# A change to a kernel

A Trainium2 kernel in raw Bass. Each change is traced through the code before it is run; then its result is given, and at the end why.

## The inputs

From the reference program:

~~~python
D_MODEL = 1024
BATCH = 1
SEQ = 1024
DEPTH = 1
D_MIX = 2 * D_MODEL
D_CONV = D_MIX // 2
D_LRU = D_MIX - D_CONV
CONV_GROUPS = 8
LRU_HEADS = 8
LRU_HEAD_DIM = D_LRU // LRU_HEADS
CONV_KERNEL = 31
SHORT_CONV = 4
LRU_C = 8.0
D_IN = 3 * D_CONV + 2 * D_LRU
EPS = 1e-6
GRID_W = 64
CTX_LEN = 256
N_MIXERS = 2
M_HEADS = 4
M_DV = D_MODEL // M_HEADS
M_DK = M_DV // 2
M_CHUNK = 128
M_PROJ = 2 * M_HEADS * M_DK + 2 * M_HEADS * M_DV + 4 * M_HEADS
F_GROUPS = 8
F_GROUP_DIM = D_MODEL // F_GROUPS
FFN_DIM = 2816
CONV_W = 3
_drawn_inputs = setup_inputs
def setup_inputs(seed=0):
    out = dict(first_inputs(seed))
    for name, value in second_inputs(seed + 1).items():
        if name != "x":
            out[name + "_2"] = value
    return out
def setup_inputs(seed=0):
    import zlib
    import numpy as np
    out = dict(_drawn_inputs(seed))
    spreads = {}
    factors = {'dw_b': 3.961,
     'cln_b': 6.651,
     'pw2_b': 3.675,
     'br': 8.0,
     'bi': 5.924,
     'ffn_conv_b_2': 7.823}
    for name, (base, spread) in spreads.items():
        noise = np.random.default_rng([zlib.crc32(name.encode()), seed]).standard_normal(out[name].shape)
        drawn = base * np.exp(spread * noise) if base else spread * noise
        out[name] = __import__('jax').numpy.asarray(drawn.astype(out[name].dtype))
    for name, factor in factors.items():
        out[name] = (out[name] * factor).astype(out[name].dtype)
    return out
~~~

## The kernel

This version passes the check below. Parts that the changes do not touch are left out, as marked.

~~~python
from contextlib import ExitStack
import concourse.bass as bass
from concourse import mybir
F32 = mybir.dt.float32
F32R = mybir.dt.float32r
ALU = mybir.AluOpType
ACT = mybir.ActivationFunctionType
ds = bass.ds
P = 128
EPS = 1e-6
BIG = 1e30
GRID = 64
def block_pair_kernel(nc, A, out):
    x, ctx = A["x"][0], A["ctx_2"][0]
    SEQ, D = x.shape
    CTX = ctx.shape[0]
    KD = D // P
    NT = SEQ // P
    NC = CTX // P
    TAPS = A["dw_w"].shape[1]
# ... lines 21 to 23 left out
    HEADS, DK, DV = 4, P, D // 4
    ALL = CTX + SEQ
    NCH = ALL // P
    HQ = HEADS * DK
    MP = A["m_in_w_2"].shape[2]
    GATE_ROW = MP - 4 * HEADS
    LRU_C = 8.0
    LOG1P_TERMS = 9
    VW = DV + 1
# ... lines 33 to 42 left out
    proj_d = dram("proj_d", [MP, ALL])
    lf_d = dram("lf_d", [2 * HEADS, ALL])
    rows_d = dram("rows_d", [5 * 2 * HEADS, ALL])
    h_d = dram("h_d", [2, SEQ, D])
    act_d = dram("act_d", [FFN, SEQ])
    stage_rows, col, fill = [], {}, [0]
# ... lines 49 to 51 left out
        col[name] = fill[0]
# ... lines 53 to 73 left out
    with ExitStack() as ctxs:
        def sb(name, shape, dt=F32):
            return ctxs.enter_context(nc.sbuf_tensor(name, shape, dt))
# ... lines 77 to 80 left out
        def share(total, *events):
            at_count = 0
            for name, n in events:
                shared[name] = (total, at_count)
                at_count += n
        share("x_high", ("xh_L1", KD), ("xh_G1", KD), ("xh_G2", KD), ("xh_G3", KD), ("xh_c", KD), ("xh_r", NT), ("xh_G6", KD), ("xh_G7", KF))
        share("x_low", ("xl_L1", KD), ("xl_G1", KD), ("xl_G2", KD), ("xl_G3", KD), ("xl_c", KD), ("xl_Gx", KD), ("xl_r", NT), ("xl_G6", KD), ("xl_G7", KF))
# ... lines 88 to 103 stand in the diff
        XL = sb("XL", [P, KD, SEQ], F32R)
        XCH = sb("XCH", [P, KD, CTX], F32R)
        XCL = sb("XCL", [P, KD, CTX], F32R)
        raw = [sb(f"raw{s}", [P, KD, P]) for s in range(2)]
        wh = [sb(f"wh{s}", [P, KD, P], F32R) for s in range(2)]
        wl = [sb(f"wl{s}", [P, KD, P], F32R) for s in range(2)]
        B1 = sb("B1", [P, KD, SEQ])
        B2 = sb("B2", [P, KD, SEQ])
        VP = SEQ + 32
        LP = SEQ + 4
        SCR = sb("SCR", [P, VP + LP + 5 * SEQ])
# ... lines 115 to 117 left out
        ident = sb("ident", [P, P])
        avg = sb("avg", [P, P])
        mask = [sb(f"mask{d}", [P, P]) for d in range(2)]
        CA = sb("CA", [P, KD, 4])
        MOD = sb("MOD", [P, 3 * KD])
        ADA = sb("ADA", [P, 6 * KD, 2])
        SC = sb("SC", [P, 9, KD])
        eps = sb("eps", [P, 1])
        small = sb("small", [P, 6, 16])
        mprev = sb("mprev", [36, NCH])
        PJc = sb("PJc", [P, NJ])
# ... lines 129 to 135 stand in the diff
        T = [SCR[:, 0:SEQ], SCR[:, VP:VP + SEQ]] + [SCR[:, VP + LP + SEQ * n:VP + LP + SEQ * (n + 1)] for n in range(5)]
        LS = T[0][:, 0:5 * 2 * HEADS * ALL // P].rearrange("p (q w) -> p q w", q=5)
        b2 = B2[:].rearrange("p k t -> p (k t)")
        b1 = B1[:].rearrange("p k t -> p (k t)")
        ls_t, sg_t, vc_t, th_t, cs_t = (b2[:, n * D:(n + 1) * D] for n in range(3, 8))
        ada_t = b2[:, 0:3 * D].rearrange("p (k n) -> p k n", k=KD)
# ... lines 142 to 147 stand in the diff
            return PV[:, col[name]:col[name] + n]
        RF, RI, RB, RM, RZ, RO = (b2[0:36, ALL * n:ALL * (n + 1)] for n in range(6))
# ... lines 150 to 164 stand in the diff
        gates_in = ev("gate_weights_landed")
        class Product:
            unit, tile = 0, 0
# ... lines 168 to 175 left out
        GcG, Gc = Product(1), Product(3 * HQ // P)
        GxG, Gx = Product(1), Product(GATE_ROW // P)
        G5 = Product(KD)
# ... lines 179 to 184 left out
        class Chain:
            def __init__(self, eng, name):
                self.eng, self.sem, self.base, self.i, self.n, self.k = eng, ev(name), 0, 0, 0, 0
            def loop(self, i, n):
                self.base, self.i, self.n, self.k = self.base + self.k, i, n, 0
            def done(self, times):
                assert self.k == self.n, (self.k, self.n)
                self.base, self.i, self.n, self.k = self.base + self.n * times, 0, 0, 0
            def sig(self, ins):
                self.k += 1
                ins.then_inc(self.sem, 1)
            def wait(self, back=0):
                self.eng.wait_ge(self.sem, self.i * self.n + (self.base + self.k - back))
            def link(self, ins):
                self.sig(ins)
# ... lines 200 to 205 stand in the diff
            def unit(U, slot, src, kc=KD, counted=False):
                sp.wait_ge(lo_done, U + 1)
                if counted:
                    sp.sem_inc(ev("sp_passed"), 1)
                sp.dma_start(raw[slot][:, 0:kc, :], src).then_inc(landed[slot], 16)
            def token_load(i, s, src):
# ... lines 212 to 214 left out
                sp.dma_start(T[1 + s], src).then_inc(ev(f"tok_in{s}"), 16)
            for name in BEGIN_AT_ONE:
                sp.sem_inc(ev(name), 1)
            sp.wait_ge(*at("stage_zero", 1))
            for t, r, n, src in stage_rows:
                sp.dma_start(SCR[r:r + n, t * P:(t + 1) * P], src).then_inc(ev("stage_in"), 16)
# ... lines 221 to 236 left out
            def l1_unit(j, pos):
                U = 6 * j + pos
                slot = pos % 2
# ... lines 240 to 322 left out
            W = ALL // 16
# ... lines 324 to 330 left out
            sp.dma_start(RI[0:HEADS, :], proj_d[GATE_ROW:GATE_ROW + HEADS, :]).then_inc(ev("rows_in"), 16)
            sp.dma_start(UN[0][32:32 + HEADS, :], proj_d[GATE_ROW + 2 * HEADS:GATE_ROW + 3 * HEADS, :]).then_inc(ev("rows_in"), 16)
# ... lines 333 to 341 left out
            unit(Gx.U + Gx.n - 1, 1, cols_of(m_in_w, 0, KD, (Gx.n - 1) * P))
            unit(G5.U, 0, cols_of(m_out_w, 0, KD, 0))
            proj_store(Gx.n - 2 + Gc.n + 2, 0, (Gx.n - 2) * P, CTX, ALL)
# ... lines 345 to 389 stand in the diff
            unit(G5.U + KD - 1, 1, cols_of(m_out_w, 0, KD, (KD - 1) * P))
            unit(G6.U, 0, cols_of(up_w, 0, KD, FFN))
            for s in range(2):
                sp.wait_ge(*at(f"x2_out{s}", 16 * KD // 2))
            sp.wait_ge(*at("read_free", NT))
# ... lines 395 to 398 left out
            def act_store(j):
                sp.wait_ge(*at("act_sb", j + 1))
                sp.dma_start(act_d[ds(P * j, P), :], T[2]).then_inc(ev("act_out"), 16)
# ... lines 402 to 429 left out
        def _(pool):
            step = Chain(pool, "pool_step")
            tt = nc.gpsimd.tensor_tensor
# ... lines 433 to 504 left out
            with pool.Fori(0, KD // 2) as i:
                for s in range(2):
# ... lines 507 to 509 left out
                    tt(T[4], T[4], T[3], ALU.add).then_inc(ev("ssq_ok"), 1)
                    tt(T[6], T[6], T[5], ALU.add).then_inc(ev("ssq_ok"), 1)
            low_tiles(GcG)
# ... lines 513 to 530 stand in the diff
            nc.gpsimd.memset(T[5], 0.0).then_inc(ev("xssq_zero"), 1)
            with pool.Fori(0, KD // 2) as i:
                for s in range(2):
# ... lines 534 to 536 left out
                    tt(T[4], T[4], T[3], ALU.add).then_inc(ev("yssq_ok"), 1)
            low_tiles(G6)
            for g in range(len(down)):
                last = g == len(down) - 1
# ... lines 541 to 551 left out
        def _(act):
# ... lines 553 to 691 left out
            with act.Fori(0, KD // 2) as i:
                for s in range(2):
# ... lines 694 to 698 left out
                    f(T[3], x1, ACT.Square).then_inc(ev("sq1"), 1)
                    f(T[5], x1, ACT.Square, scale=pcol("final_g", t)).then_inc(ev("sq_ok"), 1)
# ... lines 701 to 703 left out
            for k in range(KD):
                f(XCH[:, k, :], cn[:, k, :], ACT.Identity, scale=SC[:, 4, k:k + 1], bias=ADA[:, k, 1:2]).then_inc(ev("xh_c"), 1)
            act.wait_ge(*at("stat1_ps2", 1))
# ... lines 707 to 723 stand in the diff
                    one(0, 0, g.U + 3, PS[g.T % 2], taken[g.T % 2], (g.U + 1, 0))
            proj_tiles(GcG, 0, CTX, lambda t: pcol("gate_b"))
            proj_tiles(Gc, 1, CTX, lambda t: pcol("m_in_b", t + HEADS))
            proj_tiles(GxG, 1 + Gc.n, SEQ, lambda t: pcol("gate_b"))
# ... lines 728 to 773 stand in the diff
                    t = 2 * i + s
                    b = (G5.T + s) % 2
                    act.wait_ge(unit_used, 2 * i + (G5.U + s + 3))
                    f(B1[:, ds(t, 1), :].rearrange("p a t -> p (a t)"), PS[b][:], ACT.Copy).then_inc(ev("y_sb"), 1)
                    act.wait_ge(*at("yssq_ok", t + 1))
                    f(T[3], PS[b][:], ACT.Square).then_inc(ev("ysq_ok"), 1)
                    act.wait_ge(*at("y_sb", t + 1))
                    act.wait_ge(*at("ysq_ok", t + 1))
                    act.sem_inc(taken[b], 1)
            act.wait_ge(*at("stat2_ps", 1))
            f(T[6], PS[2][:], ACT.Sqrt, bias=eps[:]).then_inc(ev("n2_sd"), 1)
# ... lines 785 to 838 left out
        def _(pe):
            mm = nc.tensor.matmul
# ... lines 841 to 874 left out
            def token(i, s, both=True):
# ... lines 876 to 883 left out
                for k in range(KD):
                    last = nc.tensor.transpose(PS[2 + s][:, k * P:(k + 1) * P], T[3 + s][:, k * P:(k + 1) * P], ident[:])
# ... lines 886 to 894 left out
            for q in range(6):
                pe.wait_ge(*at(f"mod_in{q % 2}", 16 * (q // 2 + 1)))
                w = B2[:, 4 * (q % 2):4 * (q % 2) + 4, :].rearrange("p a (b n) -> p (a b) n", n=4 * P)
                for c in range(4):
                    for k in range(KD):
                        last = mm(PS[3][:, 8 * q + 2 * c:8 * q + 2 * c + 2], w[:, k, c * P:(c + 1) * P], CA[:, k, 0:2],
                                  start=(k == 0), stop=(k == KD - 1))
                last.then_inc(ev("mod_used"), 1)
            def ada(j, half):
                pe.wait_ge(*at("ada_in", 32 * j + 16 * (half + 1)))
                for c in range(3):
                    for k in range(KD):
                        last = mm(PS[3][:, 512 * half + 2 * c:512 * half + 2 * c + 2], ada_t[:, k, c * P:(c + 1) * P], CA[:, k, 2:4],
# ... lines 908 to 910 left out
            with pe.Fori(0, KD) as j:
# ... lines 912 to 918 left out
                for c, ps in enumerate((PS[2], PS[3])):
                    for n, (W, Y) in enumerate(((wh[0], xsH), (wl[0], xsH), (wh[0], xsL))):
                        for h in range(0, SEQ, 512):
                            last = mm(ps[:, h:h + 512], W[:, c, :], Y[:, h:h + 512], start=(n == 0), stop=(n == 2))
# ... lines 923 to 942 left out
            pe.wait_ge(*at("ada_sb", KD))
# ... lines 944 to 951 left out
            pe.wait_ge(*at("xl_c", KD))
            for g in (GcG, Gc):
                tiles(g, X=(XCH, XCL), n=CTX)
# ... lines 955 to 1011 stand in the diff
            stat(PS[2], T[4], "stat2_ps")
            pe.wait_ge(*at("xssq_ok", KD))
            stat(PS[3], T[5], "stat3_ps")
# ... lines 1015 to 1022 left out
            for t in range(NT):
                if t >= 2:
                    pe.wait_ge(*at("fin_sb", t - 1))
                for k in range(KD):
                    last = nc.tensor.transpose(PS[t % 2][:, k * P:(k + 1) * P], B1[:, k, t * P:(t + 1) * P], ident[:])
                last.then_inc(ev("out_ps"), 1)
        @block.vector
        def _(dve):
# ... lines 1031 to 1191 left out
            def g3(t, s, i, ps, tk):
                row = B2[:, ds(t, 1), :].rearrange("p a t -> p (a t)")
# ... lines 1194 to 1251 left out
            for q in range(5):
                reverse(UN[q], RQ[q])
            dve.sem_inc(ev("rows_sb"), 1)
# ... lines 1255 to 1325 stand in the diff
            for k in range(KD):
                dve.wait_ge(*at("y_sb", KD))
                step.link(V.tensor_tensor(B1[:, k, :], B1[:, k, :], T[6], ALU.mult))
                dve.wait_ge(*at(f"x2_in{k % 2}", 16 * (k // 2 + 1)))
                stt(out=B2[:, k, :], in0=B1[:, k, :], scalar=SC[:, 6, k:k + 1], in1=T[k % 2], op0=ALU.mult, op1=ALU.add).then_inc(ev("x3_sb"), 1)
# ... lines 1331 to 1333 left out
            dve.sem_inc(ev("n2_done"), 1)
# ... lines 1335 to 1367 left out
            for g, (k0, kc) in enumerate(down):
# ... lines 1369 to 1372 left out
                def down_evac(t, s, i, ps, tk, g=g):
                    row = B1[:, ds(t, 1), :].rearrange("p a t -> p (a t)")
                    ins = V.tensor_copy(row, ps[:]) if g == 0 else V.tensor_tensor(row, ps[:], row, ALU.add)
# ... lines 1376 to 1404 left out
~~~

## The check

Each version is built for the chip and then run in the instruction-level simulator with its race detector on. The run must end, and the outputs must be finite and agree with the reference within bounds. A version can fail by a data race, a semaphore race, a deadlock, NaN or inf, wrong values, a read of memory that it has not written, or a refusal by the build. The simulator fills memory that was never written with NaN and refuses most reads of bytes that still belong to an earlier tile. The race detector takes semaphore waits and drains, with what follows from them, as order. Queue order serves between TensorE's matmuls and transposes, except in the row-tile case below; on another engine it does not order a compute instruction's write after an earlier compute instruction's read, whatever the distance. It also counts as data races, when nothing orders them, two engines on one PSUM bank and 32-partition quadrant, reads included; two matmuls from different row tiles of one tiling mode into one bank and quadrant; and two Pool instructions in which different Q7 cores both read or both write the same 16 partitions, the cores being counted from each operand's start partition. A wait on an engine's compute instruction covers its earlier compute instructions. Most reads of SBUF or PSUM bytes last written under another tensor's name are refused, padding included.

## Change 1, to the kernel above

~~~diff
--- before.py
+++ after.py
@@ -88,16 +88,20 @@
         share("dve_stage", *((n, 1) for n in ("stage_zero", "pv", "pj", "mod_ok", "sc_ok", "var_ok", "n1_ms", "x1_used", "lf_sb", "rows_sb", "rec_zero", "n2_done")))
         share("pe_stage", *((n, 1) for n in ("stage_ps", "mean_ps", "var_ps", "stat1_ps", "stat1_ps2", "stat2_ps", "stat3_ps", "stat4_ps")))
         share("act_stage", *((n, 1) for n in ("lam_e", "ln_sd", "n1_sd1", "n1_sd2", "f_e", "n2_sd", "n3_sd", "n4_sd")))
+        for a, b, n in (("xsh", "w_ok", KD), ("xsl", "va_ok", KD), ("i_ok", "kw_ok", KD), ("r_ok", "t_ps", KD), ("th_ok", "e_ok", KD),
+                        ("m2", "q2_ok", KD), ("mult_ok", "d_ok", KD), ("lx_sb", "s_ps", KD), ("ls_sb", "den_ps", KD), ("a_ok", "num_ps", KD),
+                        ("rms0", "gate_ok", NT // 2 + 1), ("rms1", "hs_ok", NT // 2 + 1)):
+            share(f"{a}_then_{b}", (a, n), (b, 0))
         share("pool_stage", ("msum_zero", 1), ("pads_zero", 2), ("xssq_zero", 1))
         def ev(name):
             name = shared.get(name, (name, 0))[0]
             if name not in sems:
                 sems[name] = sem(name)
             return sems[name]
-        BEGIN_AT_ONE = ("ada_used", "cs_free0", "cs_free1", "res_free0", "res_free1", "read_free", "msum_ok", "num_ps", "xs_ok",
+        BEGIN_AT_ONE = ("ada_used", "cs_free0", "cs_free1", "res_free0", "res_free1", "read_free", "msum_ok", "xs_ok",
                         "ri_ps", "lru_out", "lru_y", "vpad_ok", "cs_out", "proj_out0", "proj_out1", "h_out0", "h_out1",
                         "ffn_conv", "ffn_silu", "act_sb", "xT_sb0", "xT_sb1", "xnT_sb0", "xnT_sb1", "xnT_pe0", "xnT_pe1",
-                        "xT_out0", "xT_out1", "cs_sb", "ada_sb", "p_ok", "num_free", "yT_ok", "act_out", "bx")
+                        "xT_out0", "xT_out1", "cs_sb", "ada_sb", "p_ok", "num_free", "yT_free0", "yT_free1", "act_out", "bx", "rec_ok", "h_sb0", "h_sb1")
         def at(name, n):
             return ev(name), n + (1 if name in BEGIN_AT_ONE else shared.get(name, (name, 0))[1])
         XH = sb("XH", [P, KD, SEQ], F32R)
@@ -129,7 +133,7 @@
         PJd = sb("PJd", [P, NJ])
         PJa = sb("PJa", [P, NJ])
         lam4 = sb("lam4", [P, 4, KD])
-        cols = [sb(f"cols{d}", [P, 24]) for d in range(2)]
+        rec_t = [sb(f"rec{d}", [P, HEADS]) for d in range(2)]
         PS = [ctxs.enter_context(nc.psum_tensor(f"PS{b}", [P, SEQ], F32)) for b in range(4)]
         vpad = SCR[:, 0:VP]
         lxpad = SCR[:, VP:VP + LP]
@@ -142,6 +146,7 @@
         xsH = XCH[:].rearrange("p k t -> p (k t)")[:, 0:SEQ]
         xsL = XCL[:].rearrange("p k t -> p (k t)")[:, 0:SEQ]
         xs_t, r_t, i_t, a_t, msum_t = T[2:7]
+        HN = T[4:6]
         def pcol(name, k=0):
             return PV[:, ds(k + col[name], 1)]
         def pvec(name, n):
@@ -150,15 +155,33 @@
         UN = [b1[0:36, 2 * D + ALL * n:2 * D + ALL * (n + 1)] for n in range(4)] + [RB]
         RQ = [RI, RF, RO, RZ, RM]
         M = []
-        for flat in (b1, b2):
-            off, m = 0, {}
-            for name, n, k in (("q", HQ, HEADS), ("k", HQ, HEADS), ("v", D, D // P), ("M", HQ, HEADS), ("U", HQ, HEADS),
-                               ("kw", HQ, HEADS), ("va", HEADS * VW, HEADS), ("q2", HQ, HEADS), ("p", HQ, HEADS),
-                               ("h", D, HEADS), ("C", HEADS * VW, HEADS)):
-                m[name] = flat[:, off:off + n].rearrange("p (k n) -> p k n", k=k)
-                off += n
-            m["rows"] = flat[0:3 * HEADS, off:off + P]
+        for d, flat in enumerate((b1, b2)):
+            m = {}
+            def take(buf, off, *parts):
+                for name, n, k in parts:
+                    m[name] = buf[:, off:off + n].rearrange("p (k n) -> p k n", k=k)
+                    off += n
+                return off
+            loaded = [("q", HQ, HEADS), ("k", HQ, HEADS), ("v", D, D // P), ("U", HQ, HEADS), ("M", HQ, HEADS)]
+            n_loaded = sum(n for _, n, _ in loaded)
+            m["slots"] = []
+            for slot, (buf, off) in enumerate(((flat, 0), (SCR, d * n_loaded))):
+                end = take(buf, off, *loaded)
+                m["slots"].append({name: m[name] for name, _, _ in loaded} | {
+                    "qkv": buf[:, off:off + 2 * HQ + D].rearrange("p (k n) -> p k n", n=P),
+                    "kv": buf[:, off + HQ:off + 2 * HQ + D].rearrange("p (k n) -> p k n", n=P),
+                    "UM": buf[:, off + 2 * HQ + D:end].rearrange("p (k n) -> p k n", n=P)})
+            end = take(flat, n_loaded, ("kw", HQ, HEADS), ("va", HEADS * VW, HEADS), ("q2", HQ, HEADS), ("p", HQ, HEADS),
+                       ("h", D, HEADS), ("C", HEADS * VW, HEADS))
             M.append(m)
+        NCOL = 3 * 2 * HEADS
+        COLS = b1[:, end:end + NCH * NCOL].rearrange("p (c n) -> p c n", n=NCOL)
+        ECOL = b2[:, end:end + NCH * 4 * HEADS].rearrange("p (c n) -> p c n", n=4 * HEADS)
+        ROWS = b2[0:NCOL, n_loaded + HQ:n_loaded + HQ + ALL]
+        def chunk_of(n, d):
+            if isinstance(n, int):
+                return n if d == 0 else (NC - 1 - n if n < NC else NC + NCH - 1 - n)
+            return n if d == 0 else n * -1 + (NC + NCH - 1)
         landed = [sem("landed0"), sem("landed1")]
         hi_done, lo_done, unit_used = sem("hi_done"), sem("lo_done"), sem("unit_used")
         taken = [sem("psum_taken0"), sem("psum_taken1")]
@@ -200,6 +223,28 @@
                 self.wait()
         def bc(a, n):
             return a.rearrange("p (h o) -> p h o", o=1).to_broadcast([a.shape[0], a.shape[1], n])
+        def recurrence(eng, prepare, heads, step=None, steps=0):
+            def pair(k, at4, seq, seq_next, more=True):
+                nxt = at4 + 1
+                if more:
+                    prepare(k + nxt // 4, nxt % 4 // 2, nxt % 2, seq_next)
+                heads(k, at4 // 2, at4 % 2, seq)
+            assert NC == 2 and NT % 2 == 0
+            prepare(0, 0, 0, False)
+            for u in range(4):
+                pair(0, u, False, u == 3)
+            with eng.Fori(0, NT // 2 - 1) as i:
+                if step:
+                    step.loop(i, steps)
+                for u in range(4):
+                    pair(i + 1, u, True, True)
+            if step:
+                step.done(NT // 2 - 1)
+            for u in range(4):
+                pair(NCH // 2 - 1, u, True, True, u < 3)
+        def indices(k, slot, d):
+            n, x = 2 * k + slot, 4 * k + (2 * slot + d)
+            return n, x, n + -NC, x + -2 * NC
         block = ctxs.enter_context(nc.Block())
         @block.sync
         def _(sp):
@@ -345,45 +390,52 @@
             proj_store(Gx.n - 1 + Gc.n + 2, 1, (Gx.n - 1) * P, CTX, ALL)
             sp.wait_ge(*at("rows_sb", 1))
             for q, (f, b) in enumerate(zip(RQ, UN)):
-                sp.dma_start(rows_d[q * 2 * HEADS:q * 2 * HEADS + HEADS, :], f[0:HEADS, :]).then_inc(ev("rows_out"), 16)
-                sp.dma_start(rows_d[q * 2 * HEADS + HEADS:(q + 1) * 2 * HEADS, :], b[32:32 + HEADS, :]).then_inc(ev("rows_out"), 16)
+                for d, r in enumerate((f[0:HEADS, :], b[32:32 + HEADS, :])):
+                    row = (2 * q + d) * HEADS if q < 3 else NCOL + (2 * d + q - 3) * HEADS
+                    sp.dma_start(rows_d[row:row + HEADS, :], r).then_inc(ev("rows_out"), 16)
             sp.wait_ge(*at("rows_out", 16 * 10))
             for s in range(2):
                 sp.wait_ge(*at(f"proj_out{s}", 16 * (1 + (Gc.n + Gx.n) // 2)))
-            def chunk_load(n, d, c, first=False, outputs=True):
-                m = M[d]
-                if not first:
-                    sp.wait_ge(*at(f"chunk_free{d}", n))
-                def load(dst, src, name="chunk_in"):
-                    sp.dma_start(dst, src).then_inc(ev(f"{name}{d}"), 16)
-                for dst, r0, k in ((m["k"], HQ, HEADS), (m["v"], 2 * HQ, D // P)):
-                    load(dst, proj_d[r0:r0 + k * P, :].rearrange("(h p) t -> p h t", p=P)[:, :, ds(c, P)])
-                for q in range(3):
-                    r = q * 2 * HEADS + d * HEADS
-                    load(m["rows"][q * HEADS:(q + 1) * HEADS, :], rows_d[r:r + HEADS, ds(c, P)])
-                for q, dst in ((3, m["U"]), (4, m["M"])):
-                    r = q * 2 * HEADS + d * HEADS
-                    load(dst, rows_d[r:r + HEADS, ds(c, P)].rearrange("(o h) t -> o h t", o=1).to_broadcast([P, HEADS, P]))
-                if outputs:
-                    load(m["q"], proj_d[0:HQ, :].rearrange("(h p) t -> p h t", p=P)[:, :, ds(c, P)], "q_in")
-            for j in range(NC):
-                chunk_load(j, 0, j * P, j == 0, False)
-                chunk_load(j, 1, (NC - 1 - j) * P, j == 0, False)
-            with sp.Fori(0, NT) as j:
-                chunk_load(j + NC, 0, j * P + CTX)
-                chunk_load(j + NC, 1, j * (-P) + (ALL - P))
+            sp.dma_start(ROWS, rows_d[0:NCOL, :]).then_inc(ev("gate_rows_in"), 16)
+            def chunk_load(n, d, slot, outputs=True):
+                m = M[d]["slots"][slot]
+                if not isinstance(n, int) or n >= 2:
+                    sp.wait_ge(*at(f"chunk_free{d}", n + -1))
+                c = chunk_of(n, d) * P
+                r0 = 0 if outputs else HQ
+                sp.dma_start(m["qkv" if outputs else "kv"],
+                             proj_d[r0:2 * HQ + D, :].rearrange("(h p) t -> p h t", p=P)[:, :, ds(c, P)]).then_inc(ev(f"chunk_in{d}{slot}"), 16)
+                r = NCOL + 2 * HEADS * d
+                sp.dma_start(m["UM"], rows_d[r:r + 2 * HEADS, ds(c, P)].rearrange("(o h) t -> o h t", o=1)
+                             .to_broadcast([P, 2 * HEADS, P])).then_inc(ev(f"chunk_in{d}{slot}"), 16)
+            def h_store(j, d):
+                sp.wait_ge(*at(f"h_sb{d}", j + 1))
+                sp.dma_start(h_d[d][ds((chunk_of(j + NC, d) + -NC) * P, P), :], M[d]["h"].rearrange("p h e -> p (h e)")).then_inc(ev(f"h_out{d}"), 16)
+            for n in range(4):
                 for d in range(2):
-                    sp.wait_ge(*at(f"h_sb{d}", j + 1))
-                    t = j * P if d == 0 else j * (-P) + (SEQ - P)
-                    sp.dma_start(h_d[d][ds(t, P), :], M[d]["h"].rearrange("p h e -> p (h e)")).then_inc(ev(f"h_out{d}"), 16)
+                    chunk_load(n, d, n % 2, n >= NC)
+            with sp.Fori(0, NT // 2 - 1) as i:
+                for u in range(2):
+                    for d in range(2):
+                        h_store(2 * i + u, d)
+                        chunk_load(2 * i + (u + NC + 2), d, u)
+            for j in range(NT - 2, NT):
+                for d in range(2):
+                    h_store(j, d)
+            def read_load(c, s):
+                o = T[s].rearrange("p (k t) -> p k t", k=KD)
+                sp.dma_start(B1[:, ds(c, 1), :], h_d[0].rearrange("(c p) e -> p c e", p=P)[:, ds(c, 1), :]).then_inc(ev(f"read_in{s}"), 16)
+                sp.dma_start(B2[:, ds(c, 1), :], h_d[1].rearrange("(c p) e -> p c e", p=P)[:, ds(c, 1), :]).then_inc(ev(f"read_in{s}"), 16)
+                sp.dma_start(o, proj_d[GATE_ROW - D:GATE_ROW, :].rearrange("(k p) t -> p k t", p=P)[:, :, ds(P * c + CTX, P)]).then_inc(ev(f"read_in{s}"), 16)
             for d in range(2):
                 sp.wait_ge(*at(f"h_out{d}", 16 * NT))
-            with sp.Fori(0, NT) as c:
-                sp.wait_ge(*at("read_free", c))
-                sp.dma_start(T[0], h_d[0][ds(P * c, P), :]).then_inc(ev("read_in"), 16)
-                sp.dma_start(T[1], h_d[1][ds(P * c, P), :]).then_inc(ev("read_in"), 16)
-                sp.dma_start(T[2].rearrange("p (k t) -> p k t", k=KD),
-                             proj_d[GATE_ROW - D:GATE_ROW, :].rearrange("(k p) t -> p k t", p=P)[:, :, ds(P * c + CTX, P)]).then_inc(ev("read_in"), 16)
+                sp.wait_ge(*at(f"chunk_free{d}", NCH))
+            for s in range(2):
+                read_load(s, s)
+            with sp.Fori(0, NT // 2 - 1) as i:
+                for s in range(2):
+                    sp.wait_ge(*at("read_free", 2 * i + s + 1))
+                    read_load(2 * i + s + 2, s)
             with sp.Fori(0, (KD - 2) // 2) as i:
                 for s in range(2):
                     unit(G5.U + 1 + 2 * i + s, 1 - s, cols_of(m_out_w, 0, KD, 2 * P * i + (1 + s) * P))
@@ -513,18 +565,20 @@
             low_tiles(Gc)
             low_tiles(GxG)
             low_tiles(Gx)
-            def q2(j, d):
-                pool.wait_ge(*at(f"q_in{d}", 16 * (j + 1)))
-                pool.wait_ge(*at("w_ok", 2 * NC + 2 * j + d + 1))
-                pool.wait_ge(*at("num_ps", HEADS * (2 * j + d)))
-                tt(M[d]["q2"], M[d]["q"], M[d]["U"], ALU.mult).then_inc(ev("q2_ok"), 1)
-            with pool.Fori(0, NT) as j:
-                for d in range(2):
-                    q2(j, d)
-            with pool.Fori(0, NT) as c:
-                pool.wait_ge(*at("so_ok", c + 1))
-                o = T[2].rearrange("p (k t) -> p k t", k=KD)
-                tt(o, o, bc(pvec("m_norm_g_2", KD), P), ALU.mult).then_inc(ev("gate_ok"), 1)
+            def q2(j, d, slot):
+                m = M[d]["slots"][slot]
+                pool.wait_ge(*at("w_ok", 2 * j + (2 * NC + d + 1)))
+                pool.wait_ge(*at("dc_ps", HEADS * 2 * j + HEADS * (2 * NC + d - 1)))
+                tt(M[d]["q2"], m["q"], m["U"], ALU.mult).then_inc(ev("q2_ok"), 1)
+            with pool.Fori(0, NT // 2) as i:
+                for u in range(2):
+                    for d in range(2):
+                        q2(2 * i + u, d, u)
+            with pool.Fori(0, NT // 2) as i:
+                for s in range(2):
+                    pool.wait_ge(*at(f"read_in{s}", 48 * i + 48))
+                    o = T[s].rearrange("p (k t) -> p k t", k=KD)
+                    tt(o, o, bc(pvec("m_norm_g_2", KD), P), ALU.mult).then_inc(ev("gate_ok"), 1)
             pool.wait_ge(*at("read_free", NT))
             pool.wait_ge(*at("xl_r", NT))
             nc.gpsimd.memset(T[4], 0.0).then_inc(ev("yssq_ok"), 1)
@@ -707,17 +761,18 @@
             f(T[3], PS[2][:], ACT.Sqrt, bias=eps[:]).then_inc(ev("n1_sd1"), 1)
             act.wait_ge(*at("n1_ms", 1))
             f(T[3], T[1], ACT.Sqrt, bias=eps[:]).then_inc(ev("n1_sd2"), 1)
-            def proj_tiles(g, n0, width, bias):
+            def proj_tiles(g, n0, width, bias, first=0, end=None, fn=ACT.Identity):
                 def one(t, par, u_wait, ps, tk, hi_args):
                     s = (n0 + par) % 2
                     high_at(*hi_args)
                     act.wait_ge(unit_used, u_wait)
                     act.wait_ge(*at(f"proj_out{s}", 8 * t + 8 * (n0 - s)))
-                    f(B1[:, s, 0:width], ps[:, 0:width], ACT.Identity, bias=bias(t)).then_inc(ev("proj_sb"), 1)
+                    f(B1[:, s, 0:width], ps[:, 0:width], fn, bias=bias(t)).then_inc(ev("proj_sb"), 1)
                     act.wait_ge(*at("proj_sb", t + (n0 + 1)))
                     act.sem_inc(tk, 1)
+                end = end or g.n
                 if g.n >= 2:
-                    with act.Fori(0, g.n // 2) as i:
+                    with act.Fori(first // 2, end // 2) as i:
                         for s in range(2):
                             one(2 * i + s, s, 2 * i + (g.U + s + 3), PS[(g.T + s) % 2], taken[(g.T + s) % 2], (g.U + 1 + s, i))
                 else:
@@ -728,46 +783,54 @@
             act.wait_ge(*at("f_in", 32))
             step.link(f(LS[:, 1, :], LS[:, 0, :], ACT.Abs))
             f(LS[:, 1, :], LS[:, 1, :], ACT.Exp, scale=-1.0).then_inc(ev("f_e"), 1)
-            proj_tiles(Gx, 2 + Gc.n, SEQ, lambda t: pcol("m_in_b", t))
-            def chunk(q, n, d, j=None):
-                m = M[d]
-                act.wait_ge(*at(f"chunk_in{d}", 112 * n + 112))
+            proj_tiles(Gx, 2 + Gc.n, SEQ, lambda t: pcol("m_in_b", t), 0, Gx.n - KD)
+            proj_tiles(Gx, 2 + Gc.n, SEQ, lambda t: pcol("m_in_b", t), Gx.n - KD, Gx.n, ACT.Sigmoid)
+            act.wait_ge(*at("cols_sb", 1))
+            f(ECOL, COLS[:, :, 2 * HEADS:NCOL], ACT.Exp).then_inc(ev("ecol"), 1)
+            def weights(k, slot, d, seq):
+                m = M[d]["slots"][slot]
+                n, x, j, y = indices(k, slot, d)
+                act.wait_ge(*at(f"chunk_in{d}{slot}", 32 * k + 32))
                 f(m["U"], m["U"], ACT.Exp).then_inc(ev("w_ok"), 1)
-                act.wait_ge(*at("t_ps", q + 1))
+                if seq:
+                    act.wait_ge(*at("d_ok", y + 1))
+                    f(m["M"], m["M"], ACT.Exp, scale=-1.0).then_inc(ev("e_ok"), 1)
+                act.wait_ge(*at("t_ps", x + 1))
                 act.wait_ge(*at("rec_zero", 1))
-                f(m["va"][:, :, 0:DV], PS[1][:].rearrange("p (h e) -> p h e", h=HEADS), ACT.Copy).then_inc(ev("va_ok"), 1)
-                act.wait_ge(*at("cols_sb", q + 1))
-                f(cols[d][:, 12:20], cols[d][:, 4:12], ACT.Exp).then_inc(ev("eg_ok"), 1)
-                if j is not None:
-                    x = 2 * j + d
-                    act.wait_ge(*at("d_ok", x + 1))
-                    f(m["M"], m["M"], ACT.Exp, scale=-1.0).then_inc(ev("e_ok"), 1)
-                    for h in range(HEADS):
-                        act.wait_ge(*at("rec_ok", HEADS * x + h + 1))
-                        if h == 0:
-                            act.wait_ge(*at(f"h_out{d}", 16 * j))
-                        bank = (PS[2][:, 512:512 + DV], PS[3][:, 0:DV])[h % 2]
-                        f(m["h"][:, h, :], bank, ACT.Copy, scale=cols[d][:, 20 + h:21 + h]).then_inc(ev("num_free"), 1)
-                    act.wait_ge(*at("num_free", HEADS * x + HEADS))
-                    act.sem_inc(ev(f"h_sb{d}"), 1)
-            for n in range(NC):
-                for d in range(2):
-                    chunk(2 * n + d, n, d)
-            with act.Fori(0, NT) as j:
-                for d in range(2):
-                    chunk(2 * j + (2 * NC + d), j + NC, d, j)
-            with act.Fori(0, NT) as c:
-                step.loop(c, 1)
-                act.wait_ge(*at("read_in", 48 * c + 48))
-                f(T[2], T[2], ACT.Sigmoid).then_inc(ev("so_ok"), 1)
+                f(M[d]["va"][:, :, 0:DV], PS[1][:].rearrange("p (h e) -> p h e", h=HEADS), ACT.Copy).then_inc(ev("va_ok"), 1)
+            def heads(k, slot, d, seq):
+                if not seq:
+                    return
+                n, x, j, y = indices(k, slot, d)
+                act.wait_ge(*at("rec_ok", y + 1))
+                act.wait_ge(*at(f"h_out{d}", 16 * j))
+                for h in range(HEADS):
+                    act.wait_ge(*at("num_ps", HEADS * y + (h + 1)))
+                    f(M[d]["h"][:, h, :], PS[3][:, DV * h:DV * (h + 1)], ACT.Copy, scale=rec_t[d][:, h:h + 1]).then_inc(ev("num_free"), 1)
+                act.wait_ge(*at("num_free", HEADS * y + HEADS))
+                act.sem_inc(ev(f"h_sb{d}"), 1)
+            recurrence(act, weights, heads)
+            def read_ssq(c):
                 act.wait_ge(*at("hs_ok", c + 1))
                 for h in range(HEADS):
-                    ins = f(T[3][:, h * DV:(h + 1) * DV], T[0][:, h * DV:(h + 1) * DV], ACT.Square, accum_out=small[:, 3, h:h + 1])
+                    e = slice(h * DV, (h + 1) * DV)
+                    ins = f(B2[:, ds(c, 1), e].rearrange("p a e -> p (a e)"), B1[:, ds(c, 1), e].rearrange("p a e -> p (a e)"), ACT.Square,
+                            accum_out=small[:, 3, h:h + 1])
                 step.link(ins)
                 f(small[:, 4, 0:HEADS], small[:, 3, 0:HEADS], ACT.Sqrt, scale=1.0 / DV, bias=eps[:]).then_inc(ev("hrms"), 1)
+            def read_high(c, s):
                 act.wait_ge(*at("yT_ok", c + 1))
-                f(XH[:, :, ds(P * c, P)], T[5].rearrange("p (k t) -> p k t", k=KD), ACT.Copy).then_inc(ev("xh_r"), 1)
-            step.done(NT)
+                f(XH[:, :, ds(P * c, P)], T[2 + s].rearrange("p (k t) -> p k t", k=KD), ACT.Copy).then_inc(ev("xh_r"), 1)
+            read_ssq(0)
+            read_ssq(1)
+            with act.Fori(0, NT // 2 - 1) as i:
+                step.loop(i, 2)
+                for s in range(2):
+                    read_ssq(2 * i + s + 2)
+                    read_high(2 * i + s, s)
+            step.done(NT // 2 - 1)
+            read_high(NT - 2, 0)
+            read_high(NT - 1, 1)
             with act.Fori(0, KD // 2) as i:
                 for s in range(2):
                     high_at(G5.U + 1 + s, i)
@@ -955,57 +1018,67 @@
             pe.wait_ge(*at("xl_Gx", KD))
             tiles(GxG)
             tiles(Gx)
-            NUM = [PS[2][:, 512:512 + VW], PS[3][:, 0:VW]]
-            DC = [PS[3][:, 512:512 + VW], PS[0][:, 512:512 + VW]]
-            def chunk(q, n, d, j=None):
-                m = M[d]
-                pe.wait_ge(*at(f"chunk_in{d}", 112 * n + 112))
-                pe.wait_ge(*at("kw_ok", q))
-                pe.wait_ge(*at("va_ok", q))
-                pe.wait_ge(*at("c_ok", HEADS * q))
+            DC = [PS[2][:, 512:512 + VW], PS[0][:, 512:512 + VW]]
+            DEN = PS[0][:, SEQ - HEADS:SEQ]
+            pe.wait_ge(taken[0], (G5.T + 1) // 2 + 1)
+            pe.wait_ge(taken[1], G5.T // 2 + 1)
+            pe.wait_ge(*at("gate_rows_in", 16))
+            for c in range(NCH):
+                last = nc.tensor.transpose(PS[1][:, NCOL * c:NCOL * (c + 1)], ROWS[:, P * c:P * (c + 1)], ident[0:NCOL, 0:NCOL])
+            last.then_inc(ev("cols_ps"), 1)
+            def transposes(k, slot, d, seq):
+                m = M[d]["slots"][slot]
+                n, x, j, y = indices(k, slot, d)
+                pe.wait_ge(*at(f"chunk_in{d}{slot}", 32 * k + 32))
+                if isinstance(x, int) and x == 0:
+                    pe.wait_ge(*at("cols_sb", 1))
+                pe.wait_ge(*at("kw_ok", x))
                 for h in range(HEADS):
                     nc.tensor.transpose(PS[0][:, h * P:(h + 1) * P], m["k"][:, h, :], ident[:])
+                pe.wait_ge(*at("va_ok", x))
                 for h in range(D // P):
-                    nc.tensor.transpose(PS[1][:, h * P:(h + 1) * P], m["v"][:, h, :], ident[:])
-                nc.tensor.transpose(PS[0][:, 512:512 + 3 * HEADS], m["rows"], ident[0:3 * HEADS, 0:3 * HEADS]).then_inc(ev("t_ps"), 1)
-                if j is not None:
-                    x = 2 * j + d
-                    pe.wait_ge(*at(f"q_in{d}", 16 * j + 16))
-                    pe.wait_ge(*at("p_ok", x))
+                    last = nc.tensor.transpose(PS[1][:, h * P:(h + 1) * P], m["v"][:, h, :], ident[:])
+                last.then_inc(ev("t_ps"), 1)
+                if seq:
+                    if not (isinstance(y, int) and y == 0):
+                        pe.wait_ge(*at("p_ok", y))
                     for h in range(HEADS):
                         last = mm(PS[2][:, h * P:(h + 1) * P], m["k"][:, h, :], m["q"][:, h, :], start=True, stop=True)
                     last.then_inc(ev("s_ps"), 1)
-                    pe.wait_ge(*at("p_ok", x + 1))
-                    pe.wait_ge(*at("q2_ok", x + 1))
-                pe.wait_ge(*at("va_ok", q + 1))
-                pe.wait_ge(*at("kw_ok", q + 1))
+            def heads(k, slot, d, seq):
+                m = M[d]
+                n, x, j, y = indices(k, slot, d)
+                pe.wait_ge(*at("va_ok", x + 1))
+                pe.wait_ge(*at("kw_ok", x + 1))
+                if seq:
+                    pe.wait_ge(*at("p_ok", y + 1))
+                    pe.wait_ge(*at("q2_ok", y + 1))
+                    pe.wait_ge(*at("rec_ok", y))
+                    pe.wait_ge(*at("c_ok", HEADS * x + -HEADS))
+                    for h in range(HEADS):
+                        mm(DEN[:, h:h + 1], m["p"][:, h, :], m["va"][:, h, DV:VW], start=True, stop=False)
+                        last = mm(DEN[:, h:h + 1], m["q2"][:, h, :], m["C"][:, h, DV:VW], start=False, stop=True)
+                    last.then_inc(ev("den_ps"), 1)
+                    pe.wait_ge(*at("num_free", HEADS * y))
                 for h in range(HEADS):
-                    if j is not None:
-                        if h >= 2:
-                            pe.wait_ge(*at("num_free", HEADS * x + h - 1))
-                        else:
-                            pe.wait_ge(*at("num_free", HEADS * x))
-                        mm(NUM[h % 2], m["p"][:, h, :], m["va"][:, h, :], start=True, stop=False)
-                        mm(NUM[h % 2], m["q2"][:, h, :], m["C"][:, h, :], start=False, stop=True).then_inc(ev("num_ps"), 1)
-                    if h >= 2:
-                        pe.wait_ge(*at("c_ok", HEADS * q + h - 1))
+                    if seq:
+                        num = PS[3][:, DV * h:DV * (h + 1)]
+                        mm(num, m["p"][:, h, :], m["va"][:, h, 0:DV], start=True, stop=False)
+                        mm(num, m["q2"][:, h, :], m["C"][:, h, 0:DV], start=False, stop=True).then_inc(ev("num_ps"), 1)
+                    pe.wait_ge(*at("c_ok", HEADS * x + (h - 1 if h >= 2 else 0)))
                     mm(DC[h % 2], m["kw"][:, h, :], m["va"][:, h, :], start=True, stop=True).then_inc(ev("dc_ps"), 1)
-            pe.wait_ge(taken[0], (G5.T + 1) // 2 + 1)
-            pe.wait_ge(taken[1], G5.T // 2 + 1)
-            pe.wait_ge(*at("rec_zero", 1))
-            for n in range(NC):
-                for d in range(2):
-                    chunk(2 * n + d, n, d)
-            with pe.Fori(0, NT) as j:
-                for d in range(2):
-                    chunk(2 * j + (2 * NC + d), j + NC, d, j)
+            recurrence(pe, transposes, heads)
             pe.wait_ge(*at("c_ok", HEADS * 2 * NCH))
-            with pe.Fori(0, NT) as c:
-                pe.wait_ge(*at("hn_ok", c + 1))
-                pe.wait_ge(*at("yT_ok", c))
-                for k in range(KD):
-                    last = nc.tensor.transpose(PS[0][:, k * P:(k + 1) * P], T[4][:, k * P:(k + 1) * P], ident[:])
-                last.then_inc(ev("hT_ps"), 1)
+            pe.wait_ge(*at("kw_ok", 2 * NCH))
+            with pe.Fori(0, NT // 2) as i:
+                for s in range(2):
+                    c = 2 * i + s
+                    pe.wait_ge(*at("hn_ok", c + 1))
+                    pe.wait_ge(*at(f"yT_free{s}", i))
+                    for k in range(KD):
+                        last = nc.tensor.transpose(PS[s][:, k * P:(k + 1) * P],
+                                                   HN[s][:, k * P:(k + 1) * P], ident[:])
+                    last.then_inc(ev("hT_ps"), 1)
             pe.wait_ge(*at("xl_r", NT))
             tiles(G5)
             pe.wait_ge(*at("yssq_ok", KD + 1))
@@ -1255,71 +1328,87 @@
             dve.wait_ge(*at("rows_out", 16 * 10))
             for s in range(2):
                 dve.wait_ge(*at(f"proj_out{s}", 16 * (1 + (Gc.n + Gx.n) // 2)))
+            dve.wait_ge(*at("cols_ps", 1))
+            V.tensor_copy(COLS, PS[1][:, 0:NCH * NCOL].rearrange("p (c n) -> p c n", n=NCOL)).then_inc(ev("cols_sb"), 1)
             for d in range(2):
                 step.link(V.memset(M[d]["C"], 0.0))
                 step.link(V.memset(M[d]["va"][:, :, DV:VW], 1.0))
             dve.sem_inc(ev("rec_zero"), 1)
-            NUM = [PS[2][:, 512:512 + VW], PS[3][:, 0:VW]]
-            DC = [PS[3][:, 512:512 + VW], PS[0][:, 512:512 + VW]]
-            def chunk(q, n, d, j=None):
-                m = M[d]
-                a, en, eg, rec = cols[d][:, 0:4], cols[d][:, 12:16], cols[d][:, 16:20], cols[d][:, 20:24]
-                dve.wait_ge(*at("t_ps", q + 1))
-                V.tensor_copy(cols[d][:, 0:12], PS[0][:, 512:512 + 3 * HEADS]).then_inc(ev("cols_sb"), 1)
-                if j is not None:
-                    x = 2 * j + d
-                    dve.wait_ge(*at(f"chunk_in{d}", 112 * n + 112))
-                    dve.wait_ge(*at("cols_sb", q + 1))
-                    step.link(V.tensor_tensor(m["M"], m["M"], bc(a, P), ALU.subtract))
+            dve.wait_ge(*at("cols_sb", 1))
+            dve.wait_ge(*at("ecol", 1))
+            step.link(V.tensor_scalar(ECOL[:, :, 0:2 * HEADS], ECOL[:, :, 0:2 * HEADS], float(DK) ** 0.5, None, ALU.mult))
+            DC = [PS[2][:, 512:512 + VW], PS[0][:, 512:512 + VW]]
+            DEN = PS[0][:, SEQ - HEADS:SEQ]
+            def col(cols, q, n, d):
+                return cols[:, ds(chunk_of(n, d), 1), (2 * q + d) * HEADS:(2 * q + d + 1) * HEADS].rearrange("p a h -> p (a h)")
+            def weigh(k, slot, d, seq):
+                m, w = M[d]["slots"][slot], M[d]
+                n, x, j, y = indices(k, slot, d)
+                if seq:
+                    dve.wait_ge(*at(f"chunk_in{d}{slot}", 32 * k + 32))
+                    step.link(V.tensor_tensor(m["M"], m["M"], bc(col(COLS, 0, n, d), P), ALU.subtract))
                     stt(out=m["M"], in0=m["M"], scalar=0.0, in1=mask[d][:].rearrange("p (o t) -> p o t", o=1).to_broadcast([P, HEADS, P]), op0=ALU.max, op1=ALU.add).then_inc(ev("d_ok"), 1)
-                dve.wait_ge(*at("eg_ok", q + 1))
-                V.tensor_tensor(m["kw"], PS[0][:, 0:HQ].rearrange("p (h n) -> p h n", h=HEADS), bc(eg, P), ALU.mult).then_inc(ev("kw_ok"), 1)
-                if j is not None:
-                    step.link(V.tensor_scalar(en, en, float(DK) ** 0.5, None, ALU.mult))
-                    dve.wait_ge(*at("s_ps", x + 1))
-                    dve.wait_ge(*at("e_ok", x + 1))
-                    V.tensor_tensor(m["p"], PS[2][:, 0:HQ].rearrange("p (h n) -> p h n", h=HEADS), m["M"], ALU.mult).then_inc(ev("p_ok"), 1)
+                dve.wait_ge(*at("t_ps", x + 1))
+                V.tensor_tensor(w["kw"], PS[0][:, 0:HQ].rearrange("p (h n) -> p h n", h=HEADS), bc(col(ECOL, 1, n, d), P), ALU.mult).then_inc(ev("kw_ok"), 1)
+                if seq:
+                    dve.wait_ge(*at("s_ps", y + 1))
+                    dve.wait_ge(*at("e_ok", y + 1))
+                    V.tensor_tensor(w["p"], PS[2][:, 0:HQ].rearrange("p (h n) -> p h n", h=HEADS), m["M"], ALU.mult).then_inc(ev("p_ok"), 1)
+            def heads(k, slot, d, seq):
+                n, x, j, y = indices(k, slot, d)
+                if seq:
+                    dve.wait_ge(*at("den_ps", y + 1))
+                    dve.wait_ge(*at(f"h_sb{d}", j))
+                    r = rec_t[d][:]
+                    step.link(stt(out=r, in0=DEN, scalar=-1.0, in1=col(ECOL, 0, n, d), op0=ALU.mult, op1=ALU.max))
+                    step.link(V.tensor_tensor(r, DEN, r, ALU.max))
+                    V.reciprocal(r, r).then_inc(ev("rec_ok"), 1)
                 last = P - 1 if d == 0 else 0
-                dve.wait_ge(*at("w_ok", q + 1))
+                dve.wait_ge(*at("w_ok", x + 1))
                 for h in range(HEADS):
-                    if j is not None:
-                        dve.wait_ge(*at("num_ps", HEADS * x + h + 1))
-                        den, r = NUM[h % 2][:, DV:VW], rec[:, h:h + 1]
-                        step.link(V.tensor_scalar(r, den, -1.0, en[:, h:h + 1], ALU.mult, ALU.max))
-                        step.link(V.tensor_tensor(r, den, r, ALU.max))
-                        V.reciprocal(rec[:, h:h + 1], rec[:, h:h + 1]).then_inc(ev("rec_ok"), 1)
-                    dve.wait_ge(*at("dc_ps", HEADS * q + h + 1))
-                    dve.wait_ge(*at("c_ok", HEADS * q + h))
-                    stt(out=m["C"][:, h, :], in0=m["C"][:, h, :], scalar=m["U"][:, h, last:last + 1], in1=DC[h % 2],
+                    dve.wait_ge(*at("dc_ps", HEADS * x + (h + 1)))
+                    C = M[d]["C"][:, h, :]
+                    stt(out=C, in0=C, scalar=M[d]["slots"][slot]["U"][:, h, last:last + 1], in1=DC[h % 2],
                         op0=ALU.mult, op1=ALU.add).then_inc(ev("c_ok"), 1)
-                dve.wait_ge(*at("c_ok", HEADS * q + HEADS))
+                dve.wait_ge(*at("c_ok", HEADS * x + HEADS))
                 dve.sem_inc(ev(f"chunk_free{d}"), 1)
-            for n in range(NC):
-                for d in range(2):
-                    chunk(2 * n + d, n, d)
-            with dve.Fori(0, NT) as j:
-                step.loop(j, 2 * (2 + 2 * HEADS))
-                for d in range(2):
-                    chunk(2 * j + (2 * NC + d), j + NC, d, j)
-            step.done(NT)
-            with dve.Fori(0, NT) as c:
-                step.loop(c, 2)
-                dve.wait_ge(*at("read_in", 48 * c + 48))
-                V.tensor_tensor(T[0], T[0], T[1], ALU.add).then_inc(ev("hs_ok"), 1)
+            recurrence(dve, weigh, heads, step, 4 * 3)
+            def read_sum(c, s, i):
+                dve.wait_ge(*at(f"read_in{s}", 48 * i + 48))
+                row = B1[:, ds(c, 1), :]
+                V.tensor_tensor(row, row, B2[:, ds(c, 1), :], ALU.add).then_inc(ev("hs_ok"), 1)
+            def read_norm(c, s, i):
                 dve.wait_ge(*at("hrms", c + 1))
                 step.link(V.reciprocal(small[:, 5, 0:HEADS], small[:, 4, 0:HEADS]))
                 dve.wait_ge(*at("hs_ok", c + 1))
-                V.tensor_tensor(T[4].rearrange("p (h e) -> p h e", h=HEADS), T[0].rearrange("p (h e) -> p h e", h=HEADS),
+                if not isinstance(c, int) or c >= 2:
+                    dve.wait_ge(*at("hT_ps", c + -1))
+                V.tensor_tensor(HN[s].rearrange("p (h e) -> p h e", h=HEADS), B1[:, ds(c, 1), :].rearrange("p a (h e) -> p (a h) e", h=HEADS),
                                 bc(small[:, 5, 0:HEADS], DV), ALU.mult).then_inc(ev("hn_ok"), 1)
+            def read_gate(c, s):
                 dve.wait_ge(*at("hT_ps", c + 1))
                 dve.wait_ge(*at("gate_ok", c + 1))
-                V.tensor_tensor(T[5], PS[0][:], T[2], ALU.mult).then_inc(ev("yT_ok"), 1)
+                V.tensor_tensor(T[2 + s], PS[s][:], T[s], ALU.mult).then_inc(ev("yT_ok"), 1)
+                dve.wait_ge(*at("yT_ok", c + 1))
+                dve.sem_inc(ev(f"yT_free{s}"), 1)
+                dve.sem_inc(ev("read_free"), 1)
                 dve.wait_ge(*at("xh_r", c + 1))
-                step.link(V.tensor_tensor(XL[:, :, ds(P * c, P)], T[5].rearrange("p (k t) -> p k t", k=KD),
-                                          XH[:, :, ds(P * c, P)].bitcast(F32), ALU.subtract))
-                dve.sem_inc(ev("xl_r"), 1)
-                dve.sem_inc(ev("read_free"), 1)
-            step.done(NT)
+                V.tensor_tensor(XL[:, :, ds(P * c, P)], T[2 + s].rearrange("p (k t) -> p k t", k=KD),
+                                XH[:, :, ds(P * c, P)].bitcast(F32), ALU.subtract).then_inc(ev("xl_r"), 1)
+                dve.wait_ge(*at("xl_r", c + 1))
+            read_sum(0, 0, 0)
+            read_norm(0, 0, 0)
+            read_sum(1, 1, 0)
+            read_norm(1, 1, 0)
+            with dve.Fori(0, NT // 2 - 1) as i:
+                step.loop(i, 2)
+                for s in range(2):
+                    read_sum(2 * i + s + 2, s, i + 1)
+                    read_gate(2 * i + s, s)
+                    read_norm(2 * i + s + 2, s, i + 1)
+            step.done(NT // 2 - 1)
+            read_gate(NT - 2, 0)
+            read_gate(NT - 1, 1)
             dve.wait_ge(*at("n2_sd", 1))
             step.link(V.reciprocal(T[6], T[6]))
             dve.wait_ge(*at("xssq_zero", 1))
~~~

### Trace

1. Hunks in diff order.
 - Names: ten stage semaphores paired through `share`, plus `rms0`/`rms1` pairs; `BEGIN_AT_ONE` loses `num_ps` and `yT_ok`, gains `yT_free0/1`, `rec_ok`, `h_sb0/1`.
 - Buffers: `cols` becomes `rec_t`; `HN = T[4:6]`; two load slots per direction, in `b1`/`b2` and `SCR`; `COLS`, `ECOL`, `ROWS`; `chunk_of`.
 - Helpers: `recurrence` (prepare of pair x+1 before heads of pair x), `indices`.
 - SP: new row order in `rows_d`, one `ROWS` load, merged chunk loads, `h_store`, `read_load` into B1/B2/T[s].
 - Pool: `q2` waits on `dc_ps`; the gate multiply uses T[s].
 - ACT: Sigmoid in the projection, one Exp into `ECOL`, `weights`/`heads`, pipelined read.
 - PE: gate transposes to PS[1]; `DC` in PS[2] and PS[0]; `DEN` in PS[0]; numerators in PS[3]; HN transposes into PS[s].
 - DVE: `cols_sb` once, `weigh`/`heads`, pipelined read.

2. Sizes. NCH = 10, HEADS = 4, HQ = 512, VW = 257. Loaded parts: 512+512+1024+512+512 = 3072. Then 512+1028+512+512+1024+1028 = 4616, so `end` = 7688. `COLS` ends at 7928 and `ECOL` at 7848, inside 8192. Slot 1 in SCR ends at 6144 of 7204. `ROWS` covers b2 3584..4864, under `va` and `q2` of d = 1. The memset of that `va` comes after DVE's `cols_ps` wait, which follows PE's last read of `ROWS`. This closes.

3. Row mapping. q < 3 gives rows 0..23 in order (q, d). For q = 3, 4 the rows are 24, 28 for d = 0 and 32, 36 for d = 1. `UM` loads eight rows from 24 + 8d, U then M, the order of `loaded`. `ECOL` is the exp of columns 8..23, so its q = 0 is the old `en` and q = 1 the old `eg`; the sqrt(DK) scale covers columns 0..7, the `en` half. Values agree with the old form. The Sigmoid tiles 16..23 are rows 2048..3071, exactly what `read_load` takes.

4. Slots. Does the load of n overwrite a slot still in use? It waits `chunk_free{d}` for n-1, meaning chunk n-2 is finished. `chunk_free` follows `c_ok`, which follows `dc_ps`, which follows PE's wait on `q2_ok`. For d = 1, `chunk_of` gives 1, 0, then 9, 8, ..., 2. For n = 2 the wait is 1, for n = 3 it is 2. Whether an earlier SCR reader (such as `x2_out`) is finished by then rests on omitted lines. The printed reuse closes.

5. Single buffers. `va`, `kw`, `p` of pair x+1 overwrite those of x-1. PE runs heads(x-1), then prepare(x+1), whose `t_ps` and `s_ps` cover the earlier matmuls. `q2` at x waits `dc_ps` 4(x-1), which covers heads(x-2). With x = 4, that is 12. These close.

6. PSUM banks in the recurrence. Each `PS[b]` is 1024 fp32, two banks.
 - PS[0] low: k transposes. PS[0] high: `DC[1]` at 512..768 and `DEN` at 1020..1023.
 - PS[1]: v transposes.
 - PS[2] low: scores. PS[2] high: `DC[0]`.
 - PS[3] low: numerators h = 0, 1. PS[3] high: h = 2, 3.
 Two sharings need order: `DEN` with `DC[1]`, and numerator neighbours. The Trainium skill's PSUM page says two engines on one bank and quadrant collide at disjoint columns too, reads included.

7. `DEN` read against the `DC[1]` write, at x = 4, y = 0. PE ends the denominators with `last.then_inc(ev("den_ps"), 1)`, waits `num_free` for 0, writes numerator 0, waits `c_ok` for 16, writes `DC[0]`, writes numerator 1, waits `c_ok` for 16 again, then writes `DC[1]` in PS[0] high. DVE waits `den_ps` for 1 and runs `stt(out=r, in0=DEN, ...)` and `V.tensor_tensor(r, DEN, r, ALU.max)`. Does PE wait for these reads? `rec_ok` is waited only as `at("rec_ok", y)`, the previous pair's. `c_ok` 16 is the last increment of heads(3), before DVE reads `DEN`. Nothing orders the h = 1 write with DVE's reads: a bank conflict. Only h = 3, through `c_ok` 18, is ordered. With y = 7 in the middle or y = 15 at the end, the counts shift by 4 per pair and the gap remains.

8. `DEN` write against the previous `DC[1]` read. At x = 4, `pe.wait_ge(*at("c_ok", HEADS * x + -HEADS))` asks for 12, heads(2) complete. The h = 3 read of `DC[1]` in heads(3) raises `c_ok` to 16. Do PE's other waits cover it? `kw_ok` 5 and `p_ok` 1 come from DVE's weigh(4), which `recurrence` places before DVE's heads(3). `q2_ok` 1 rests on `w_ok` 5 and `dc_ps` 12. `rec_ok` 0 is met at once. So the `DEN` matmul may write PS[0] high while DVE still reads `DC[1]` there. This too is unordered.

9. Numerators at x = 4. ACT waits `at("num_ps", HEADS * y + (h + 1))`, count 1 for h = 0, and copies `PS[3][:, 0:256]`. PE, after `num_ps` 1 and the `DC[0]` matmul, writes numerator 1 to `PS[3][:, 256:512]`, the same bank. Its only `num_free` wait is `HEADS * y` = 0, before the h loop; `c_ok` 16 says nothing of ACT's copy. The write and the read are unordered. The same holds for h = 2 against h = 3 in the high bank. The removed code alternated the two numerators between banks of PS[2] and PS[3], with `num_free` waits at h >= 2; those waits are gone.

10. Operand legality. The DEN matmuls have one moving column and fp32 output; each head's start and stop pair is consecutive, so clearing the bank's bits cannot damage an open group. DVE's `stt` and max each take one PSUM input. The local `def col` in the vector block leaves `pcol` and `pvec` on the outer dictionary; a direct use in omitted vector lines cannot be judged.

11. Progress at the first pairs. `h_sb{d}` and `rec_ok` start at one, so DVE's wait for j = 0 and PE's for y = 0 pass. PE prepares pair 1 after `kw_ok` 1 and `va_ok` 1, which need `t_ps` 1 and nothing of pair 1. At x = 4, `den_ps` needs `p_ok` 1, from weigh(4), ahead of DVE's heads(3). At x = 5, PE needs `rec_ok` of y = 0, which depends on `den_ps` 1 and on nothing later from PE. No cycle appears.

12. Read phase. `HN[s]` is rewritten after `hT_ps` c-1, the transpose of c-2; PS[s] after `yT_free{s}` i; T[s] is reloaded after `read_free`. T[2+s] is rewritten after DVE waited `xh_r` and `xl_r`. These close.

13. Weighing: layout, values and progress hold as far as printed. Steps 7, 8 and 9 give three unordered pairs on shared PSUM banks, all reached at the first sequence pair x = 4. Steps 7 and 9 are missing edges whatever the timing, before any output exists. The forecast is a data race by PSUM bank conflict.

Verdict before the run: it fails with a data race (chance of passing: 4 in 100).

### Result

The version failed with a data race.

~~~text
PsumBankConflict: PSUM bank conflict (core 0): PE WRITE(PS0) and the earlier DVE READ(PS0) both use PSUM bank 1, partitions 0-31, and nothing orders them: the earlier instruction is DVE instruction #624 and engine PE is only synchronized with DVE instructions through #622.
Prior Instruction I-6595 : DVE TensorScalarPtr wait:S[dc_ps]>=16 out=[dt.float32@B2_set+7431:[[8192, 128], [1, 257]]] in=[dt.float32@B2_set+7431:[[8192, 128], [1, 257]], dt.float32@SCR_set+5504:[[7204, 128], [1, 1]], dt.float32@PS0_set+512:[[1024, 128], [1, 257]]] op0=AluOpType.mult reverse0=False op1=AluOpType.add reverse1=False apply_transpose=False is_tensor_scalar_addr=False is_scalar_tensor_tensor=True is_tensor_tensor_scan=False negate_second_output=False  update:S[c_ok]++1
Current Instruction I-4486 :  PE Matmult wait:S[c_ok]>=R[PE_tmp_4483] out=[dt.float32@PS0_set+1020:[[1024, 128], [1, 1]]] in=[dt.float32@B1_set+3840:[[8192, 128], [1, 1]], dt.float32@B1_set+5124:[[8192, 128], [1, 128]]] start_tensor_calc=True stop_tensor_calc=False tile_size=(128, 128) tile_position=(0, 0) 
~~~

## Trying a fix

Step 8 found this: `DEN` at PS0+1020 meets DVE's `DC[1]` read at PS0+512, guarded by `dc_ps` 16. PE stands at #622, from x = 3's `c_ok` 14; #624 raises 16. `HEADS * x` supplies it. Steps 7 and 9 need the other two edges.

~~~diff
--- before.py
+++ after.py
@@ -806,5 +806,5 @@
                 act.wait_ge(*at(f"h_out{d}", 16 * j))
                 for h in range(HEADS):
-                    act.wait_ge(*at("num_ps", HEADS * y + (h + 1)))
+                    act.wait_ge(*at("num_ps", HEADS * y + (2 * (h // 2) + 2)))
                     f(M[d]["h"][:, h, :], PS[3][:, DV * h:DV * (h + 1)], ACT.Copy, scale=rec_t[d][:, h:h + 1]).then_inc(ev("num_free"), 1)
                 act.wait_ge(*at("num_free", HEADS * y + HEADS))
@@ -1055,9 +1055,10 @@
                     pe.wait_ge(*at("q2_ok", y + 1))
                     pe.wait_ge(*at("rec_ok", y))
-                    pe.wait_ge(*at("c_ok", HEADS * x + -HEADS))
+                    pe.wait_ge(*at("c_ok", HEADS * x))
                     for h in range(HEADS):
                         mm(DEN[:, h:h + 1], m["p"][:, h, :], m["va"][:, h, DV:VW], start=True, stop=False)
                         last = mm(DEN[:, h:h + 1], m["q2"][:, h, :], m["C"][:, h, DV:VW], start=False, stop=True)
                     last.then_inc(ev("den_ps"), 1)
+                    pe.wait_ge(*at("rec_ok", y + 1))
                     pe.wait_ge(*at("num_free", HEADS * y))
                 for h in range(HEADS):
~~~

`c_ok` 4x ends the old `DC[1]` reads; `rec_ok` y + 1 ends the `DEN` reads before a new `DC[1]`. ACT starts on a bank only when both its numerators are written, and `num_free` guards reuse. DVE reaches `rec_ok` from `den_ps` and earlier pairs' stores, and numerators 1 and 3 need no copy of their own pair, so no cycle appears. The remaining risk is a hidden fault in the read phase or left-out lines. Chance of passing: 77 in 100.

The patched version deadlocked.

~~~text
DeadlockException: Deadlock detected!
simulate(): machine quiescent with 7 timeline(s) still parked — deadlock:
  Core 0: SP waits for DVE, DVE waits for SP.
  The program has branches, so an instruction said to be still to come may never run.
  Core 0: SP is stuck at I-7557 (FusedRegOps, just before kernel.py:427): read_free (Sem113) is 1 and must be >= 2. DVE I-7058 (EventSemaphore, just before kernel.py:1397) would add 1, but comes 6 instructions after I-7747, where DVE is stuck; 3 more instructions would add to it.
  Core 0: DVE is stuck at I-7747 (FusedRegOps, just before kernel.py:1380): read_in0 (Sem187) is 48 and must be >= 96. SP I-765 (DMACopy, kernel.py:427) would add 16, but comes 1 instruction after I-7557, where SP is stuck; 2 more instructions would add to it.
[cut]
~~~

### A second try, on top of the first

The bank conflicts no longer stop the run; a deadlock that they hid now shows, and no step of the trace named it. SP is stuck on `read_free`, 1 where 2 is needed: `2 * i + s + 1` is 1 at i = 0, s = 0, plus the start at one. DVE is stuck on `read_in0`, 48 where 96 is needed: `read_sum(2, 0, 1)` wants the load of c = 2. It stands before `read_gate(0, 0)`, which raises `read_free` and lets SP load into T[0]. So the gate must come first. Its tail waits `xh_r` 1 from ACT's `read_high(0, 0)`, which stands behind `read_ssq(2)` and its `hs_ok` 3, so ACT needs the same swap. Dropping SP's wait would overwrite a T[0] still in use.

~~~diff
--- before.py
+++ after.py
@@ -827,6 +827,6 @@
                 step.loop(i, 2)
                 for s in range(2):
+                    read_high(2 * i + s, s)
                     read_ssq(2 * i + s + 2)
-                    read_high(2 * i + s, s)
             step.done(NT // 2 - 1)
             read_high(NT - 2, 0)
@@ -1405,6 +1405,6 @@
                 step.loop(i, 2)
                 for s in range(2):
+                    read_gate(2 * i + s, s)
                     read_sum(2 * i + s + 2, s, i + 1)
-                    read_gate(2 * i + s, s)
                     read_norm(2 * i + s + 2, s, i + 1)
             step.done(NT // 2 - 1)
~~~

Gate c needs the transposes of c and Pool's gate, both free of load c + 2; it then raises `read_free`, its tail waits for ACT's copy, also free of that load, SP loads, and sum, squares and norm of c + 2 follow. ACT still makes one link per `read_ssq`, two per iteration, and `hs_ok` c + 1 still follows the norm of c - 1, which orders reuse of `small`. The last two gates match outside the loops. A later fault in left-out lines is the main risk. Chance of passing: 85 in 100.

The patched version passed the check.

The pass confirms the bank waits and the read order together; no hunk ran alone, nor was it run on a chip. The faults are cured, with more order than needed: `rec_ok` at `y + 1` also holds back numerator 0 and `DC[0]`, though only the h = 1 `DC[1]` write needs it. The `rec_ok` wait at `y` is now redundant. The swap gives up nothing that could run: with SP's waits as they stand, load c + 2 needs gate c, so its sum could never come first.

## Why change 1 failed

Two engines conflict on one PSUM bank and quadrant even at disjoint columns: the check says so, and so does the Trainium skill's PSUM page. By that page overlap on a chip raises an error and can return wrong data; the harm on a chip is not run. The earlier kernel also had `DC[1]` in PS[0], but PE waited `at("c_ok", HEADS * q)` before its first write to that bank. It kept neighbouring numerators in different PSUM tensors and waited `num_free` before reusing one.

The second fault has its own rule: with two buffers, the consumer must release a buffer before it waits for that buffer's next load. The first two chunks are loaded without a `read_free` wait, but each later one needs the gate that last read its T[s]. The earlier read loop kept this order: DVE waited for its load, used it and raised `read_free` within one iteration. The same rule binds ACT, whose copy lets the gate's tail finish and whose squares need the next sum.

The trace in hindsight. Step 8 decided the first failure: it names the exact pair, with 12 asked and 16 needed. It left out the 14 of `c_ok` that PE had already met, which does not reach the h = 3 update. Step 13 singles out steps 7 and 9 as the missing edges "whatever the timing", yet step 8's edge is equally missing and is the one reported. The conflicts of steps 7 and 9 were not run separately; the patched version orders both.

Step 11 looked for a cycle only at the first pairs. Step 12 noted that T[s] is reloaded after `read_free`, but closed the read phase on buffer reuse alone. It did not ask whether DVE reaches that increment before it waits for the reload, and the second run deadlocked there. Step 13's claim that progress holds as far as printed is therefore false: the lines of this cycle are printed. Step 4's earlier SCR readers and step 10's direct uses of `col` rested on left-out lines.

To carry over. When a PSUM result shares a bank and 32-partition quadrant with another, list every access to them by other engines, reads included, and check that the waits order each against the writer's, with disjoint columns counted as shared. When a software pipeline moves the next preparation ahead of the current work, recount which updates its semaphores still cover. Then check progress in every pipelined phase: no engine may wait for a buffer's next load before it has released that buffer.
